# A change to a kernel

A Trainium2 kernel in Tile. Each change is traced through the code before it is run; then its result is given, and at the end why.

## The inputs

From the reference program:

~~~python
D_MODEL = 1024
BATCH = 1
SEQ = 512
DEPTH = 2
GRID_W = 64
CTX_LEN = 256
N_GROUPS = 4
GROUP_W = D_MODEL // N_GROUPS
HEAD_DIM = GROUP_W // 4
SGU_HEADS = 4
SGU_CHUNK = 128
MLSTM_HEADS = 4
MLSTM_CHUNK = 128
QK_CONV = 3
ATT_HEADS = 4
ATT_KV_HEADS = 2
ATT_GROUP = ATT_HEADS // ATT_KV_HEADS
ATT_BLOCK = 128
WINDOW = 128
ROPE_BASE = 10000.0
AXIS_ROT = HEAD_DIM // 2
AXIS_FREQ = AXIS_ROT // 2
POOL_WINDOWS = (2, 4, 8, 16)
POOL_CH = GROUP_W // len(POOL_WINDOWS)
FFN_HIDDEN = -(-(8 * D_MODEL) // (3 * 256)) * 256
EPS = 1e-6
SGU_COLS = 2 * GROUP_W
MLSTM_COLS = 4 * GROUP_W + 4 * MLSTM_HEADS
ATT_Q = ATT_HEADS * HEAD_DIM
ATT_KV = ATT_KV_HEADS * HEAD_DIM
ATT_COLS = ATT_Q + 2 * ATT_KV
POOL_COLS = GROUP_W
OFF_MLSTM = SGU_COLS
OFF_ATT = OFF_MLSTM + MLSTM_COLS
OFF_POOL = OFF_ATT + ATT_COLS
IN_COLS = OFF_POOL + POOL_COLS
kernel_name = 'hybrid_parallel_groups_flow_backbone'
F32 = jnp.float32
_drawn_inputs = setup_inputs
def setup_inputs(seed: int = 0) -> dict:
    key = jax.random.key(seed)
    ks = jax.random.split(key, 19)
    nrm = lambda k, shape, s: jax.random.normal(k, shape, F32) * s
    x = nrm(ks[0], (BATCH, SEQ, D_MODEL), 1.0)
    c = nrm(ks[1], (BATCH, D_MODEL), 1.0)
    ctx = nrm(ks[2], (BATCH, CTX_LEN, D_MODEL), 1.0)
    c_ctx = nrm(ks[3], (D_MODEL,), 1.0)
    w_mod = nrm(ks[4], (DEPTH, D_MODEL, 6 * D_MODEL), 0.5 * D_MODEL ** -0.5)
    b_mod = nrm(ks[5], (DEPTH, 6 * D_MODEL), 0.02)
    norm_g = 1.0 + nrm(ks[6], (DEPTH, 4, D_MODEL), 0.05)
    w_in = nrm(ks[7], (DEPTH, D_MODEL, IN_COLS), D_MODEL ** -0.5)
    w_out = nrm(ks[8], (DEPTH, D_MODEL, D_MODEL), D_MODEL ** -0.5)
    sgu_w = nrm(ks[9], (DEPTH, SGU_HEADS, SGU_CHUNK, SGU_CHUNK), SGU_CHUNK ** -0.5)
    sgu_b = 1.0 + nrm(ks[10], (DEPTH, SGU_HEADS, SGU_CHUNK), 0.05)
    mlstm_conv_w = nrm(ks[11], (DEPTH, QK_CONV, 2 * GROUP_W), QK_CONV ** -0.5)
    f_bias = jnp.linspace(3.0, 6.0, MLSTM_HEADS)
    is_forget = jnp.array([0.0, 1.0, 0.0, 1.0], dtype=F32)
    mlstm_gate_b = nrm(ks[12], (DEPTH, 4, MLSTM_HEADS), 0.1) + is_forget[None, :, None] * f_bias[None, None, :]
    mlstm_norm_g = 1.0 + nrm(ks[13], (DEPTH, GROUP_W), 0.05)
    attn_sink = nrm(ks[14], (DEPTH, ATT_HEADS), 1.0)
    pool_w = nrm(ks[15], (DEPTH, len(POOL_WINDOWS), POOL_CH, POOL_CH), POOL_CH ** -0.5)
    pool_scale = 1.0 + nrm(ks[16], (DEPTH, GROUP_W), 0.1)
    w_ffn_in = nrm(ks[17], (DEPTH, D_MODEL, 2 * FFN_HIDDEN), D_MODEL ** -0.5)
    w_ffn_out = nrm(ks[18], (DEPTH, FFN_HIDDEN, D_MODEL), FFN_HIDDEN ** -0.5)
    return {'x': x, 'c': c, 'ctx': ctx, 'c_ctx': c_ctx, 'w_mod': w_mod, 'b_mod': b_mod, 'norm_g': norm_g,
            'w_in': w_in, 'w_out': w_out, 'sgu_w': sgu_w, 'sgu_b': sgu_b, 'mlstm_conv_w': mlstm_conv_w,
            'mlstm_gate_b': mlstm_gate_b, 'mlstm_norm_g': mlstm_norm_g, 'attn_sink': attn_sink,
            'pool_w': pool_w, 'pool_scale': pool_scale, 'w_ffn_in': w_ffn_in, 'w_ffn_out': w_ffn_out}
def setup_inputs(seed=0):
    import zlib
    import numpy as np
    out = dict(_drawn_inputs(seed))
    spreads = {}
    factors = {}
    for name, (base, spread) in spreads.items():
        noise = np.random.default_rng([zlib.crc32(name.encode()), seed]).standard_normal(out[name].shape)
        drawn = base * np.exp(spread * noise) if base else spread * noise
        out[name] = __import__('jax').numpy.asarray(drawn.astype(out[name].dtype))
    for name, factor in factors.items():
        out[name] = (out[name] * factor).astype(out[name].dtype)
    return out
~~~

## The kernel

This version passes the check below. Parts that the changes do not touch are left out, as marked.

~~~python
import math
from collections import deque
from contextlib import ExitStack
import numpy as np
import concourse.bass as bass
import concourse.tile as tile
from concourse import mybir
from concourse._compat import with_exitstack
F32 = mybir.dt.float32
F32R = mybir.dt.float32r
BF16 = mybir.dt.bfloat16
I32 = mybir.dt.int32
# ... lines 13 to 15 left out
AX = mybir.AxisListType
PSUM = bass.MemoryType.PSUM
P = 128
D = 1024
KT = D // P
NX = 512
NC = 256
# ... lines 23 to 143 left out
class Arena:
# ... lines 145 to 163 left out
    def get(self, name, dtype=F32):
        home = self if self.free else self.other
        self.borrowed += home is not self
        tag = home.free.popleft()
        self.low = min(self.low, len(self.free))
        self.count += 1
        t = self.pool.tile([P, SLOT], dtype, tag=tag, name=f"{name}_{self.key}{self.count}")
        return Slot(home if home.lends else self, tag, t)
class HL:
    def __init__(self, ar, name, nk, n):
        per = max(1, 512 // n)
        self.nk, self.n, self.per = nk, n, per
# ... lines 176 to 190 left out
    def __init__(self, ar, name, nk, n, pad=0):
        per = max(1, SLOT // (n + pad))
# ... lines 193 to 222 left out
class Build:
    def __init__(self, tc, es, I, out, dbg=None):
        self.tc, self.nc, self.I, self.out, self.dbg = tc, tc.nc, I, out, dbg
# ... lines 226 to 243 left out
        self.ar = self.main
        self.modrow = Arena(self.sp, "modrow", 1)
        self.bg = deque()
        self.sums = {}
# ... lines 248 to 253 left out
        self.ph = 0
# ... lines 255 to 270 left out
    def small(self, tag, shape, dtype=F32, bufs=2):
        return self.sp.tile(shape, dtype, tag=tag, name=self.name(tag), bufs=bufs)
# ... lines 273 to 279 left out
        if self.dbg is not None and key in self.dbg:
            self.nc.sync.dma_start(out=self.dbg[key], in_=ap)
    def load_consts(self):
        nc, cp, I = self.nc, self.cp, self.I
# ... lines 284 to 294 left out
        nc, cp, I = self.nc, self.cp, self.I
# ... lines 296 to 302 left out
        self.pe_x = ld("pedge", [P, 2, 16])
        self.pinv = ld("pinv", [P, 2])
# ... lines 305 to 320 left out
    def load_params(self, l, p=None):
        nc, I = self.nc, self.I
        first, p = p is None, p or Stream()
# ... lines 324 to 366 left out
        per = max(1, HALF // m)
# ... lines 368 to 385 left out
        ph, self.ph = self.ph, 7
        ws = [self.weights(src, shape, i < hold) for i, (src, shape) in enumerate(units)]
        self.ph = ph
# ... lines 389 to 409 left out
    def mac3(self, out, lh, ll, rh, rl, first, last, more=False):
        nc = self.nc
        nc.tensor.matmul(out, lh, rh, start=first, stop=False, skip_group_check=more)
        nc.tensor.matmul(out, lh, rl, start=False, stop=False, skip_group_check=more)
        nc.tensor.matmul(out, ll, rh, start=False, stop=last, skip_group_check=more)
    def dense(self, out, w, a, t0, n, w0=0, nk=KT, late=False, ks=None):
        nc = self.nc
        ks = ks or range(nk)
        for i in ks:
            f, z = i == ks[0], i == ks[-1]
            if isinstance(a, Quarters) and n > a.half:
                for q in range(2):
                    c = slice(q * a.half, q * a.half + a.half)
# ... lines 423 to 428 left out
            elif n == 512 and self.fine:
                for q in range(2):
                    c = slice(q * 256, q * 256 + 256)
# ... lines 432 to 447 left out
    def square(self, sq, k, x, n, t0=0, full=None, evac=False):
        nc = self.nc
        if k < 2:
            if t0 == 0:
                s = self.temp("sq", full or n, evac)
                sq.append((s.t, s))
# ... lines 454 to 458 left out
        if k >= (T["acce"] if evac else T["acc"] if self.ar is self.main else T["accc"]):
            sq.append((a, s))
# ... lines 461 to 469 left out
    def rms_end(self, parts, n, norm=False):
# ... lines 471 to 474 left out
        ps = rings[T["xsum" if x else "csum"]]()
        nt = n // P
        one = T["one"]
        if len(parts) == 2 and (one == 3 or one == 1 and norm or one == 2 and not norm):
# ... lines 479 to 482 left out
        for j, (a, _) in enumerate(order):
# ... lines 484 to 486 left out
        for _, s in full:
            if s is not None:
                s.free()
        v = self.small("rmsv", [P, 4])
        y = self.small("rmsy", [P, 4])
        nc.vector.tensor_scalar(out=v[:, 0:nt], in0=ps[:, 0:nt], scalar1=1.0 / D, scalar2=EPS, op0=ALU.mult, op1=ALU.add)
        self.rsqrt(y[:, 0:nt], v[:, 0:nt], f"n{nt}")
        ps = rings[T["xbc" if x else "cbc"]]()
# ... lines 495 to 497 left out
    def modnorm(self, st, h, A, B, t0, n):
        nc = self.nc
        r = self.rms(st.x, t0, n)
        for k in range(KT):
# ... lines 502 to 505 left out
            nc.scalar.activation(hi, tt, AF.Identity, bias=B[:, k:k + 1])
            if T["mnk"][k] == "V":
                nc.vector.scalar_tensor_tensor(out=lo, in0=tt, scalar=B[:, k:k + 1], in1=hi.bitcast(F32), op0=ALU.add, op1=ALU.subtract)
            else:
                nc.scalar.activation(tt, tt, AF.Identity, bias=B[:, k:k + 1])
                nc.gpsimd.tensor_tensor(out=lo, in0=tt, in1=hi.bitcast(F32), op=ALU.subtract)
# ... lines 512 to 524 left out
    def silu_c(self):
        nc = self.nc
        t = self.small("sc", [P, KT, 2], bufs=1)
        nc.scalar.activation(t, self.cc, AF.Tanh, scale=0.5)
        nc.vector.scalar_tensor_tensor(out=t, in0=t, scalar=1.0, in1=self.cc, op0=ALU.add, op1=ALU.mult)
        self.cs = self.cp.tile([P, KT, 32], F32, tag="cs", name="cs")
        nc.gpsimd.memset(self.cs, 0.0)
        nc.vector.tensor_scalar_mul(self.cs[:, :, 0:2], t, 0.5)
    def mods(self, l, parts, p, ahead=False):
# ... lines 534 to 536 left out
        def pair(part, k0, box):
            ps = self.mm() if ahead else self.ms()
            for k in (k0, k0 + 1):
                ws = []
                if ahead:
                    for i in range(2):
                        s = self.main.get("wm")
                        s.free()
                        ws.append(s.t[:, 0:512])
# ... lines 546 to 550 left out
                for i in range(2):
                    o = 64 * (k % 2) + 32 * i
                    nc.tensor.matmul(ps[o:o + 32, :], self.cs[:, k, :], ws[i], start=True, stop=True, tile_position=(0, o))
            if k0 == 0:
                box.append(self.modrow.get("modrow"))
# ... lines 556 to 571 left out
        for part in parts:
            box = []
            for k0 in range(0, KT, 2):
                self.bg.append(lambda part=part, k0=k0, box=box: pair(part, k0, box))
    def mods_sums(self, l, parts, p, streams):
        nc = self.nc
        p.mod = getattr(p, "mod", None) or self.pp.tile([P, 48, 2], F32, tag=f"mod{l}", name=f"mod{l}")
        def pair(part, i, k0, acc):
            raw = self.wr.tile([P, UNIT], F32, tag="wr", name=self.name("wr"))
            c = slice(i * 512, i * 512 + 512)
            nc.sync.dma_start(out=raw.rearrange("p (k c) -> p k c", k=2), in_=self.I["wmod"][l, part, k0:k0 + 2, :, c].rearrange("k p c -> p k c"))
            if k0 == 0:
                acc += [self.main.get("macc") for _ in range(streams)]
            for k in (k0, k0 + 1):
                w = raw[:, (k - k0) * 512:(k - k0) * 512 + 512]
                for s in range(streams):
                    t = acc[s].t[:, 0:512]
                    if k == 0:
                        nc.vector.tensor_scalar(out=t, in0=w, scalar1=self.cs[:, k, s:s + 1], scalar2=1.0, op0=ALU.mult, op1=ALU.mult)
                    else:
                        nc.vector.scalar_tensor_tensor(out=t, in0=w, scalar=self.cs[:, k, s:s + 1], in1=t, op0=ALU.mult, op1=ALU.add)
# ... lines 593 to 602 left out
        for part in parts:
            for i in range(2):
                acc = []
                for k0 in range(0, KT, 2):
                    self.bg.append(lambda part=part, i=i, k0=k0, acc=acc: pair(part, i, k0, acc))
    def mod_col(self, p, l, s, kind):
# ... lines 609 to 615 left out
        elif kind[0] == "G":
# ... lines 617 to 627 left out
    def halved(self, units, a, n, body, hold=0, nk=KT, late=0):
        ph, self.ph = self.ph, 8
        ws = [self.weights(src, shape, hold=i < hold) for i, (src, shape) in enumerate(units)]
        self.ph = ph
# ... lines 632 to 642 left out
    def z_rows(self, l, h, which, c0, c1, n):
        pss = [self.mm() for _ in range(n // P)]
# ... lines 645 to 658 left out
    def conv_silu(self, ps, w, tsc, n, dst, zp=None):
        nc = self.nc
        if zp is None:
            zp = self.conv_pad(n)
            nc.scalar.activation(zp.t[:, 1:n + 1], ps, AF.Copy)
# ... lines 664 to 682 left out
    def layer_norm_heads(self, dst, src, eps, tag):
        nc = self.nc
        st = self.small(f"bs{tag}", [P, 4, 6])
        mv = self.small(f"bm{tag}", [P, 4, 2])
        v = self.small(f"bv{tag}", [P, 4])
        y = self.small(f"by{tag}", [P, 4])
# ... lines 689 to 694 left out
        if T["ln" + tag] == "V":
            for h in range(4):
                nc.vector.tensor_scalar(out=dst[:, h, :], in0=src[:, h, :], scalar1=mv[:, h, 0:1], scalar2=y[:, h:h + 1],
                                        op0=ALU.subtract, op1=ALU.mult)
            return
        b = self.small(f"bb{tag}", [P, 4])
        nc.vector.scalar_tensor_tensor(out=b, in0=mv[:, :, 0], scalar=-1.0, in1=y, op0=ALU.mult, op1=ALU.mult)
        for h in range(4):
            nc.scalar.activation(dst[:, h, :], src[:, h, :], AF.Identity, scale=y[:, h:h + 1], bias=b[:, h:h + 1])
    def rows_a(self, st):
        nc = self.nc
        nch = st.n // P
        st.vaug, st.vaug_slots = [], []
        for c in range(0, nch, 2):
            s = self.ar.get("vaug")
            st.vaug_slots.append(s)
            for j in range(2):
                v = s.t[:, j * 260:j * 260 + 260].rearrange("p (h e) -> p h e", h=4)
                nc.gpsimd.memset(v[:, :, 64:65], 1.0)
                st.vaug.append(v)
        st.g = self.small(f"g{st.key}", [P, nch, 2, 2, 4])
    def rows_a_take(self, st, c, ps, p):
        nc = self.nc
        nc.scalar.activation(st.vaug[c][:, :, 0:64], ps[:, 0:256].rearrange("p (h e) -> p h e", h=4), AF.Copy)
# ... lines 719 to 721 left out
        for c, ps in enumerate(self.z_rows(l, h, "A", 0, WRA, st.n)):
# ... lines 723 to 725 left out
    def in_halves(self, l, st, h, p):
        nc = self.nc
        n = st.n
        st.k = F32T(self.ar, "k", 2, n)
        st.q = F32T(self.ar, "q", 2, n)
# ... lines 731 to 733 left out
        zps = [self.conv_pad(n) for _ in wt]
        for t0 in (0, n // 2):
            for i, w in enumerate(wt):
                ps = self.mm()
                self.dense(ps[:, 0:n // 2], w, h, t0, n // 2, late=i < T["latei"])
                nc.scalar.activation(zps[i].t[:, t0 + 1:t0 + n // 2 + 1], ps[:, 0:n // 2], AF.Copy)
            for c in range(t0 // P, (t0 + n // 2) // P):
                ps = self.mm()
                for k in range(KT):
                    cs = slice(c * P, (c + 1) * P)
                    w = wr[k // 2]
                    self.mac3(ps[:, 0:WRA], h.h[k][:, cs], h.l[k][:, cs], w.h[k % 2], w.l[k % 2], k == 0, k == KT - 1)
# ... lines 746 to 751 left out
    def in_rows_b(self, l, st, h, sgu):
# ... lines 753 to 756 left out
        st.av = F32T(self.ar, "av", nch, 128)
# ... lines 758 to 760 left out
        for c, ps in enumerate(pss):
            nc.scalar.activation(st.av.t[c], ps[:, 0:128], AF.Copy)
# ... lines 763 to 769 left out
        st.q = F32T(self.ar, "q", 2, st.n)
        for i, ps in enumerate(self.z_tiles(l, h, T_Q, st.n)):
            self.conv_silu(ps, p.convw[:, i, :], 0.5, st.n, st.q.t[i])
    def in_k(self, l, st, h, p):
        st.k = F32T(self.ar, "k", 2, st.n)
        for i, ps in enumerate(self.z_tiles(l, h, T_K, st.n)):
# ... lines 776 to 778 left out
        st.o = F32T(self.ar, "o", 2, st.n)
        for i, ps in enumerate(self.z_tiles(l, h, T_O, st.n)):
            nc.scalar.activation(st.o.t[i], ps, AF.Tanh, scale=0.5)
            self.e(T["op1"]).tensor_scalar(out=st.o.t[i], in0=st.o.t[i], scalar1=1.0, scalar2=1.0, op0=ALU.add, op1=ALU.mult)
    def rope(self, ps, n):
        nc = self.nc
        r = self.ar.get("rope")
        sw = self.ar.get("sw")
        for q in range(4):
            nc.scalar.activation(sw.t[32 * q:32 * q + 32, 0:n], ps[32 * (q ^ 1):32 * (q ^ 1) + 32, :], AF.Copy)
# ... lines 789 to 793 left out
    def in_aq(self, l, st, h, rope):
        nc = self.nc
        n = st.n
        per = max(1, 512 // n)
        st.aq_slots = [self.ar.get("aq", F32R) for _ in range(4 // per)]
        st.aq = [st.aq_slots[i // per].t[:, (i % per) * n:(i % per) * n + n] for i in range(4)]
        for i, ps in enumerate(self.z_tiles(l, h, T_AQ, n)):
            s = self.rope(ps, n) if rope else None
            src = s.t[:, 0:n] if rope else ps
            for u in range(2):
                a, b = 64 * u, 64 - 64 * u
                q = st.aq[2 * i + u]
                nc.scalar.activation(q[a:a + 64, :], src[a:a + 64, :], AF.Copy, scale=0.125)
                nc.vector.scalar_tensor_tensor(out=q[b:b + 64, :], in0=src[a:a + 64, :], scalar=0.125,
                                               in1=q[a:a + 64, :].bitcast(F32), op0=ALU.mult, op1=ALU.subtract)
            if rope:
                s.free()
    def in_ak(self, l, st, h, rope):
        nc = self.nc
        n = st.n
        per = max(1, 512 // n)
        st.ak_slots = [self.ar.get("ak", F32R) for _ in range(4 // per)]
        t = [st.ak_slots[i // per].t[:, (i % per) * n:(i % per) * n + n] for i in range(4)]
        st.ak = [(t[0], t[1]), (t[2], t[3])]
        ps, = self.z_tiles(l, h, T_AK, n)
        s = self.rope(ps, n) if rope else None
        src = s.t[:, 0:n] if rope else ps
        for u in range(2):
            a, b = 64 * u, 64 - 64 * u
            kh, kl = st.ak[u]
            nc.scalar.activation(kh[a:a + 64, :], src[a:a + 64, :], AF.Copy)
            nc.scalar.activation(kh[b:b + 64, :], src[a:a + 64, :], AF.Copy)
            for o in (a, b):
                nc.vector.tensor_tensor(out=kl[o:o + 64, :], in0=src[a:a + 64, :], in1=kh[a:a + 64, :].bitcast(F32), op=ALU.subtract)
# ... lines 828 to 832 left out
    def in_u(self, l, st, h):
        n = st.n
        slots = [self.ar.get("u") for _ in range(n // 256)]
        st.u_slots = slots
        st.u = []
# ... lines 838 to 841 left out
        for i, ps in enumerate(self.z_tiles(l, h, T_U, n)):
# ... lines 843 to 853 left out
    def in_pool(self, l, st, h):
        nc = self.nc
        n = st.n
        st.pz = []
        for ps in self.z_tiles(l, h, T_PL, n):
            s = self.ar.get("pz")
            nc.gpsimd.memset(s.t[:, 0:8], 0.0)
            nc.gpsimd.memset(s.t[:, n + 8:n + 16], 0.0)
            nc.scalar.activation(s.t[:, 8:n + 8], ps, AF.Copy)
            st.pz.append(s)
            yield
    def all(self, steps):
        for _ in steps:
            pass
    def mix_tile(self, st, i):
        if i not in st.mixt:
            pair = HL(self.ar, f"mix{i // 2}", 2, st.n)
            st.mixp.append(pair)
# ... lines 872 to 875 left out
        st.mixt, st.mixp = {}, []
# ... lines 877 to 881 left out
        st.mix = Stream()
        st.mix.h = [st.mixt[i][0] for i in range(KT)]
        st.mix.l = [st.mixt[i][1] for i in range(KT)]
        st.mix.free = lambda: [x.free() for x in st.mixp]
# ... lines 886 to 909 left out
    def pool(self, st, p):
        nc = self.nc
        n = st.n
        for i in range(2):
            z = st.pz[i].t
            s2 = self.ar.get("s2")
            add = lambda o, a, b: nc.gpsimd.tensor_tensor(out=o, in0=a, in1=b, op=ALU.add)
            if i == 0:
                add(s2.t[:, 7:n + 9], z[:, 6:n + 8], z[:, 7:n + 9])
                s4 = self.ar.get("s4")
                add(s4.t[64:P, 8:n + 8], s2.t[64:P, 7:n + 7], s2.t[64:P, 9:n + 9])
                lo_s, hi_s, others = s2, s4, []
            else:
                add(s2.t[:, 1:n + 15], z[:, 0:n + 14], z[:, 1:n + 15])
                s4 = self.ar.get("s4")
                add(s4.t[:, 2:n + 14], s2.t[:, 1:n + 13], s2.t[:, 3:n + 15])
                s8 = s2
                add(s8.t[:, 4:n + 12], s4.t[:, 2:n + 10], s4.t[:, 6:n + 14])
                add(s4.t[64:P, 8:n + 8], s8.t[64:P, 4:n + 4], s8.t[64:P, 12:n + 12])
                lo_s, hi_s = s8, s4
# ... lines 930 to 941 stand in the diff
            s2.free()
            s4.free()
            hi, lo = self.mix_tile(st, 6 + i)
            nc.scalar.activation(hi, ps[:, 0:n], AF.Copy, scale=p.psc[:, i:i + 1])
            nc.vector.scalar_tensor_tensor(out=lo, in0=ps[:, 0:n], scalar=p.psc[:, i:i + 1], in1=hi.bitcast(F32), op0=ALU.mult, op1=ALU.subtract)
            st.pz[i].free()
    def attention(self, st, ctx, p, local, ring=None):
        nc = self.nc
        ring = ring or self.mx
        n = st.n
        nb = n // P
        for j in range(nb):
            lo_b, hi_b = (max(0, j - 1), min(nb, j + 2)) if local else (0, 0)
            nl = (hi_b - lo_b) * P
            qs = slice(j * P, (j + 1) * P)
            probs = []
            pb_slots = [self.ar.get("pb") for _ in range(2)]
            for h in range(4):
                kh, kl = ctx.ak[h // 2]
                pc = ring()
                nc.tensor.matmul(pc[:, 0:NC], st.aq[h][:, qs], kh, start=True, stop=False)
                nc.tensor.matmul(pc[:, 0:NC], st.aq[h][:, qs], kl, start=False, stop=True)
                mxs = self.small("mxs", [P, 8], bufs=4)
                nc.vector.tensor_reduce(out=mxs[:, 0:1], in_=pc[:, 0:NC], axis=AX.X, op=ALU.max, negate=True)
                if local:
                    kh, kl = st.ak[h // 2]
                    ks = slice(lo_b * P, hi_b * P)
                    pl = ring()
                    nc.tensor.matmul(pl[:, 0:nl], st.aq[h][:, qs], kh[:, ks], start=True, stop=False)
                    nc.tensor.matmul(pl[:, 0:nl], st.aq[h][:, qs], kl[:, ks], start=False, stop=False)
                    edges = [(b, m) for b, m in ((j - 1, 0), (j + 1, 1)) if lo_b <= b < hi_b]
                    for b, m in edges:
                        o = (b - lo_b) * P
                        nc.tensor.matmul(pl[:, o:o + P], self.identb, self.band[:, m, :], start=False, stop=(b, m) == edges[-1])
                    nc.vector.tensor_reduce(out=mxs[:, 1:2], in_=pl[:, 0:nl], axis=AX.X, op=ALU.max, negate=True)
                    nc.vector.scalar_tensor_tensor(out=mxs[:, 2:3], in0=mxs[:, 0:1], scalar=mxs[:, 1:2], in1=p.nsink[:, h:h + 1], op0=ALU.min, op1=ALU.min)
                else:
                    nc.vector.tensor_tensor(out=mxs[:, 2:3], in0=mxs[:, 0:1], in1=p.nsink[:, h:h + 1], op=ALU.min)
                nm = mxs[:, 2:3]
                pb = pb_slots[h // 2].t[:, (h % 2) * NC:(h % 2) * NC + NC]
                nc.scalar.activation(pb, pc[:, 0:NC], AF.Exp, bias=nm, accum_out=mxs[:, 3:4])
                nc.scalar.activation(mxs[:, 4:5], p.sink[:, h:h + 1], AF.Exp, bias=nm)
                if local:
                    pa_s = self.ar.get("pa")
                    pa = pa_s.t[:, 0:nl]
                    nc.scalar.activation(pa, pl[:, 0:nl], AF.Exp, bias=nm, accum_out=mxs[:, 5:6])
                    nc.vector.scalar_tensor_tensor(out=mxs[:, 6:7], in0=mxs[:, 3:4], scalar=mxs[:, 4:5], in1=mxs[:, 5:6], op0=ALU.add, op1=ALU.add)
                else:
                    pa_s = pa = None
                    nc.vector.tensor_tensor(out=mxs[:, 6:7], in0=mxs[:, 3:4], in1=mxs[:, 4:5], op=ALU.add)
                nc.vector.reciprocal(mxs[:, 7:8], mxs[:, 6:7])
                self.scale(T["pb"], pb, pb, mxs[:, 7:8])
                if local:
                    self.scale(T["pa"], pa, pa, mxs[:, 7:8])
                probs.append((pa_s, pa, pb))
            blocks = [(ctx, b, "b", b) for b in range(NC // P)] + [(st, b, "a", b - lo_b) for b in range(lo_b, hi_b)]
            po = self.mx()
            for i0 in range(0, len(blocks), 2):
                grp = blocks[i0:i0 + 2]
                w = 2 * P * len(grp)
                pts = []
                for kv in range(2):
                    pt = self.mx()
                    for i, (_, _, w_, o) in enumerate(grp):
# ... lines 1006 to 1009 left out
                    s = self.ar.get("pt")
                    self.copy(s.t[:, 0:w], pt[:, 0:w])
                    pts.append(s)
                for i, (stream, b, _, _) in enumerate(grp):
# ... lines 1014 to 1021 left out
            for s in pb_slots:
# ... lines 1023 to 1029 left out
        if local:
# ... lines 1031 to 1033 left out
    def copy(self, out, in_):
        self.cpy_i += 1
        if T["cpy"][self.cpy_i % len(T["cpy"])] == "A":
            self.nc.scalar.activation(out, in_, AF.Copy)
        else:
            self.nc.vector.tensor_copy(out, in_)
    def gates(self, st, states_only):
# ... lines 1041 to 1043 left out
        sm = lambda tag, shape, dt=F32: self.small(f"{tag}{key}", shape, dt, bufs=1)
# ... lines 1045 to 1048 left out
        nc.scalar.activation(e, e, AF.Exp, scale=-1.0)
# ... lines 1050 to 1058 left out
        gs = self.ar.get("gs")
# ... lines 1060 to 1062 left out
        ps = self.mx()
        pb = ps[:, 0:8 * nch].rearrange("p (c d h) -> p c d h", c=nch, d=2)
        for d in range(2):
            nc.tensor.matmul(pb[:, :, d, :], self.tri[:, d, :], lf[:, :, d, 0:4], start=True, stop=True)
        st.b = sm("b", shp)
        nc.vector.tensor_copy(st.b, pb)
        nc.vector.tensor_tensor(out=ap[:, :, :, 0:4], in0=li, in1=st.b, op=ALU.subtract)
        st.a = ap
# ... lines 1071 to 1073 left out
        rows = self.ar.get("rows")
        nc.scalar.activation(rows.t[0:64, 0:n], pr[0:64, 0:n], AF.Copy)
# ... lines 1076 to 1080 left out
        m = self.ar.get("m")
# ... lines 1082 to 1084 left out
        mend = self.small("mend" + key, [64, 1])
# ... lines 1086 to 1089 left out
        for j in range(nch):
            for d in range(2):
                c = j if d == 0 else nch - 1 - j
                r = slice(32 * d, 32 * d + 4)
# ... lines 1094 to 1099 left out
        st.mend = mend
        iv = rows
        for c in range(nch):
            nc.scalar.activation(iv.t[0:64, c * P:(c + 1) * P], m.t[0:64, c * P:(c + 1) * P], AF.Exp, scale=-1.0, bias=mp[:, c:c + 1])
# ... lines 1104 to 1106 left out
        for d in range(2):
            e_ = P - 1 if d == 0 else 0
            for hh in range(2):
                o = (2 * d + hh) * nch
                nc.tensor.matmul(pd[:, o:o + nch], selF[0:64, 2 * d + hh, :], iv3[:, :, e_], start=True, stop=True)
        st.dec = sm("dec", [P, 2, 2, nch])
        nc.vector.tensor_copy(st.dec.rearrange("p d h c -> p (d h c)"), pd[:, 0:4 * nch])
        if states_only:
# ... lines 1115 to 1124 left out
            nc.scalar.activation(w, w, AF.Exp)
# ... lines 1126 to 1133 left out
        st.em = sm("em", shp)
        nc.vector.tensor_tensor(out=st.em, in0=pm[:, 0:8 * nch].rearrange("p (c d h) -> p c d h", c=nch, d=2), in1=st.b, op=ALU.add)
        nc.scalar.activation(st.em, st.em, AF.Exp, scale=-1.0)
        rs = []
        for src in (m, iv):
            s = self.ar.get("rs", F32R)
            nc.scalar.activation(s.t[0:64, 0:n], src.t[0:64, 0:n], AF.Copy)
            nc.vector.tensor_tensor(out=s.t[64:P, 0:n], in0=src.t[0:64, 0:n], in1=s.t[0:64, 0:n].bitcast(F32), op=ALU.subtract)
            rs.append(s)
        rows.free()
        m.free()
        st.dm = [F32T(self.ar, "dm", 4, n) for _ in range(2)]
        for d in range(2):
            for h in range(4):
# ... lines 1148 to 1150 left out
                for c in range(nch):
                    cs = slice(c * P, (c + 1) * P)
                    nc.scalar.activation(st.dm[d].t[h][:, cs], pm[:, cs], AF.Exp, bias=ap[:, c, d, h:h + 1])
        gs.free()
        st.w = lambda c, d, h: st.dm[d].t[h][:, c * P + (P - 1 if d == 0 else 0):c * P + (P if d == 0 else 1)]
        st.qi = [F32T(self.ar, "qi", 2, n) for _ in range(2)]
        for d in range(2):
            for hh in range(2):
                pi = self.mx()
                nc.tensor.matmul(pi[:, 0:n], self.selI[:, 2 * d + hh, :], rs[1].t[:, 0:n], start=True, stop=True)
                nc.vector.tensor_tensor(out=st.qi[d].t[hh], in0=pi[:, 0:n], in1=st.q.t[hh], op=ALU.mult)
# ... lines 1162 to 1166 left out
        st.kr = F32T(self.ar, "kr", n // P, 256)
# ... lines 1168 to 1170 left out
                for i in range(2):
                    c = 2 * c2 + j
                    nc.tensor.transpose(ps[:, (2 * j + i) * P:(2 * j + i + 1) * P], st.k.t[i][:, c * P:(c + 1) * P], self.ident)
            self.copy(st.kr.slots[c2].t[:, 0:512], ps)
    def state_update(self, st, c, d, first):
        nc = self.nc
        kw = self.ar.temp("kw", 256)
        k3 = st.kr.t[c].rearrange("p (h e) -> p h e", h=4)
        w3 = kw.t[:, 0:256].rearrange("p (h e) -> p h e", h=4)
        for h in range(4):
            self.scale(T["kw"], w3[:, h, :], k3[:, h, :], st.w(c, d, h))
        ps = self.mx()
        p3 = ps[:, 0:130].rearrange("p (u e) -> p u e", u=2)
        for h in range(4):
            r = 64 * (h % 2)
            nc.tensor.matmul(p3[r:r + 64, h // 2, :], w3[:, h, :], st.vaug[c][:, h, :], start=True, stop=True, tile_position=(0, r))
        kw.free()
# ... lines 1188 to 1207 stand in the diff
            for d in range(2):
                self.state_update(st, j if d == 0 else nch - 1 - j, d, j == 0)
        st.k.free()
        st.kr.free()
        for s in st.vaug_slots:
            s.free()
    def mlstm(self, st, p, fresh, keep):
        nc = self.nc
        n = st.n
        nch = n // P
        kws = {}
        ends = {0: range(nch if keep else nch - 1), 1: range(nch if keep else nch - 1)}
        for d in range(2):
            for j in ends[d]:
                c = j if d == 0 else nch - 1 - j
                kws[c, d] = self.ar.get("kw") if (j % 2 == 0) else kws[(c - 1 if d == 0 else c + 1), d]
                k3 = st.kr.t[c].rearrange("p (h e) -> p h e", h=4)
                w3 = kws[c, d].t[:, (j % 2) * 256:(j % 2) * 256 + 256].rearrange("p (h e) -> p h e", h=4)
# ... lines 1226 to 1228 left out
        for h in range(4):
            r = slice(64 * (h % 2), 64 * (h % 2) + 64)
            ps = self.mx()
            for c in range(nch):
                cs = slice(c * P, (c + 1) * P)
                nc.tensor.matmul(ps[:, cs], st.k.t[h // 2][r, cs], st.q.t[h // 2][r, cs], start=True, stop=True)
            for d in range(2):
                nc.vector.tensor_tensor(out=st.dm[d].t[h], in0=ps[:, 0:n], in1=st.dm[d].t[h], op=ALU.mult)
        for x in (st.q, st.k, st.kr):
            x.free()
        hs = F32T(self.ar, "hs", nch, 256)
        done, turn = set(), []
        for j in range(nch):
            yield
            for d in range(2):
                c = j if d == 0 else nch - 1 - j
                cs = slice(c * P, (c + 1) * P)
                zero = fresh and j == 0
                ps = self.mx()
                ph = ps[:, 0:260].rearrange("p (h e) -> p h e", h=4)
# ... lines 1249 to 1257 stand in the diff
                    w3 = kws[c, d, "v"]
                    for h in range(4):
                        r = 64 * (h % 2)
                        nc.tensor.matmul(p3[r:r + 64, h // 2, :], w3[:, h, :], st.vaug[c][:, h, :], start=True, stop=True, tile_position=(0, r))
                    self.new_state(st, c, d, p3, zero)
                    if j % 2 == 1 or j == len(ends[d]) - 1:
                        kws[c, d].free()
                dn = self.small("dn", [P, 4], bufs=4)
                nc.vector.tensor_tensor(out=dn, in0=ph[:, :, 64], in1=st.em[:, c, d, :], op=ALU.max)
                nc.vector.scalar_tensor_tensor(out=dn, in0=ph[:, :, 64], scalar=-1.0, in1=dn, op0=ALU.mult, op1=ALU.max)
                nc.vector.reciprocal(dn, dn)
                rb = dn.unsqueeze(2).to_broadcast([P, 4, 64])
                h3 = hs.t[c].rearrange("p (h e) -> p h e", h=4)
                if c not in done:
                    done.add(c)
                    nc.vector.tensor_tensor(out=h3, in0=ph[:, :, 0:64], in1=rb, op=ALU.mult)
                    continue
                t = self.ar.temp("ht", 256)
                t3 = t.t[:, 0:256].rearrange("p (h e) -> p h e", h=4)
                nc.vector.tensor_tensor(out=t3, in0=ph[:, :, 0:64], in1=rb, op=ALU.mult)
# ... lines 1278 to 1281 left out
                turn.append(lambda t=t, cs=cs: self.mlstm_out(st, p, t, cs))
        turn.pop()()
        hs.free()
        for d in range(2):
            st.dm[d].free()
            st.qi[d].free()
# ... lines 1288 to 1290 left out
    def mlstm_out(self, st, p, t, cs):
# ... lines 1292 to 1295 left out
        for i in range(2):
            o = st.o.t[i][:, cs]
            nc.vector.scalar_tensor_tensor(out=o, in0=pt[:, i * P:(i + 1) * P], scalar=p.mng[:, i:i + 1], in1=o, op0=ALU.mult, op1=ALU.mult)
            hi, lo = self.mix_tile(st, 2 + i)
            self.split(hi[:, cs], lo[:, cs], o, eng=self.e(T["mixs"]))
        t.free()
    def evac_y(self, y, m, ps, t0, n, sq, first, last, full=None):
        nc = self.nc
        yt = y.t[m][:, t0:t0 + n]
        if first and T["evac"][m % len(T["evac"])] == "V":
            nc.vector.tensor_copy(yt, ps)
        elif first:
            nc.scalar.activation(yt, ps, AF.Copy)
# ... lines 1309 to 1312 left out
    def out_proj(self, l, st, G, whole=KT, hold=0, then=None, between=None, after=None):
# ... lines 1314 to 1325 left out
        if whole < KT:
            body = lambda i, ps, t0: self.evac_y(y, whole + i, ps, t0, n // 2, sq, True, True, n)
            mark = self.halved([(self.I["wo"][l, m], (KT, P)) for m in range(whole, KT)], st.mix, n, body, hold)
            self.ends(st, y, G, sq, mark, then, st.mix.free, after)
# ... lines 1330 to 1333 left out
    def ends(self, st, y, G, sq, mark, then, free, after):
        n = st.n // 2
        second = sq[2 + (len(sq) - 2) // 2:]
        del sq[2 + (len(sq) - 2) // 2:]
        with self.urgent(mark):
            self.residual(st, y, G, 0, n, sq)
            then(0, n)
        free()
        mark = self.tc.cur_priority
        if after:
            after()
        sq += second
        with self.urgent(mark):
            self.residual(st, y, G, n, n, sq)
            then(n, n)
# ... lines 1349 to 1357 left out
    def strassen_rhs(self, h):
# ... lines 1359 to 1362 left out
        tt = lambda c, o, a, b, op=ALU.subtract: self.e(c).tensor_tensor(out=o, in0=a, in1=b, op=op)
        for i in range(KT // 4):
            x = []
            for q, (b, c) in enumerate(zip((b11, b12, b22, b21), T["sre"])):
                s = self.ar.get("sx")
                x.append(s)
# ... lines 1369 to 1383 left out
    def form_sums(self, engines, first, second, both):
        a11, a12, a21, a22 = first[:, 0:512], first[:, 512:1024], second[:, 0:512], second[:, 512:1024]
        s2, s1 = both[:, 0:512], both[:, 512:1024]
        tt = lambda i, o, a, b, op=ALU.subtract: self.e(engines[i]).tensor_tensor(out=o, in0=a, in1=b, op=op)
# ... lines 1388 to 1397 left out
    def weight_sums(self, l, js):
        nc = self.nc
        def task(j):
            first, second, both = self.raw_unit(self.I["wfi"][l, j, 0]), self.raw_unit(self.I["wfi"][l, j, 1]), self.raw_unit()
            self.form_sums(T["sap"], first, second, both)()
# ... lines 1403 to 1406 left out
            nc.sync.dma_start(out=d[:, 1, 4:8], in_=v(first[:, 512:1024]))
        self.bg2.extend(lambda j=j: task(j) for j in js)
    def strassen_pair(self, l, j, h, rhs, g, jj):
        nc = self.nc
        n = h.half
        first = self.raw_unit(self.I["wfi"][l, j, 0])
# ... lines 1413 to 1418 left out
        else:
# ... lines 1420 to 1422 left out
            then = self.form_sums(T["sad"], first, second, both)
            last, s3, s4 = second[:, 512:1024], second[:, 0:512], first[:, 512:1024]
        lhs = [first[:, 0:512], first[:, 512:1024], both[:, 0:512], both[:, 512:1024], s3, s4, last]
# ... lines 1426 to 1431 left out
        for i in range(7):
# ... lines 1433 to 1441 left out
            ps, first = [(z, True), (y, True), (z, False), (w, True), (z, False), (w, False), (z, False)][i]
            for k in range(KT // 2):
                c = slice(k * P, k * P + P)
                self.mac3(ps[:, 0:n], hi[:, c], lo[:, c], rhs[i].h[k], rhs[i].l[k], first and k == 0, k == KT // 2 - 1, not first)
            if i == 0:
                nc.scalar.activation(p1, z[:, 0:n], AF.Copy, scale=0.5)
            elif i == 1:
                nc.vector.scalar_tensor_tensor(out=c1t[:, 0:n], in0=y[:, 0:n], scalar=0.5, in1=p1, op0=ALU.mult, op1=ALU.add)
            elif i == 2:
                nc.scalar.activation(q, z[:, 0:n], AF.Copy, scale=0.5)
            elif i == 3:
                nc.scalar.activation(p5t, w[:, 0:n], AF.Copy)
            elif i == 4:
                nc.vector.tensor_tensor(out=c2t, in0=z[:, 0:n], in1=p5t, op=ALU.add)
                p5.free()
            elif i == 5:
# ... lines 1458 to 1472 left out
    def ffn_tiles(self, l, y, g, j0, j1, whole, n, sq, first, end, ring):
        for m in range(whole):
            w = self.weights(*self.ffo(l, m, j0, j1), ring=None if end else self.wq)
            ps = ring()
            self.dense(ps[:, 0:n], w, g, 0, n, nk=j1 - j0)
            self.evac_y(y, m, ps[:, 0:n], 0, n, sq, first, end)
            yield
    def ffn_seven(self, l, st, h, G, chunks, first, hold, last, hold2, then, between, after):
# ... lines 1481 to 1486 left out
        def body(i, ps, t0):
            pair.append(ps)
# ... lines 1489 to 1491 left out
        self.halved([win(j, u) for j in range(first) for u in range(2)], h, n, body, hold, late=T["latef"])
        if between:
            between()
        for j in range(first, j1):
# ... lines 1496 to 1500 left out
        st.src = self.dr.tile([P, KT, n], F32, tag=f"xs{l}", name=f"xs{l}")
# ... lines 1502 to 1504 left out
        sums, rhs = self.strassen_rhs(h)
        y = F32T(self.ar, "y", KT, n)
        for ci, (k0, k1) in enumerate(rest):
            outs = self.ffn_tiles(l, y, g, j0, j1, KT, n, sq, ci == 0, False, self.mx)
            ahead = 0 if ci else T["fco"]
            for _ in range(ahead):
# ... lines 1511 to 1513 left out
            for i, _ in enumerate(self.strassen_tiles(l, k0, k1, h, rhs, gn)):
# ... lines 1515 to 1528 left out
        self.ends(st, y, G, sq, mark, then, g.free, after)
        y.free()
    def ffn(self, l, st, h, G, chunks, first=0, hold=0, last=0, hold2=0, then=None, between=None, after=None):
# ... lines 1532 to 1535 left out
        per = 2 if st.n == NC else 1
        win = lambda j, u: (self.I["wfi"][l, j, u], (KT, P))
        for ci, (j0, j1) in enumerate(chunks):
            g = HL(self.ar, "g", j1 - j0, n)
            j = j0
            if first and j == 0:
                pair = []
                def body(i, ps, t0):
                    pair.append(ps)
# ... lines 1545 to 1547 left out
                self.halved([win(j, u) for j in range(first) for u in range(2)], h, n, body, hold, late=T["latef"])
                if between:
                    between()
                j = first
# ... lines 1552 to 1576 left out
            if end and then:
                body = lambda i, ps, t0: self.evac_y(y, whole + i, ps, t0, n // 2, sq, False, True, n)
                mark = self.halved([self.ffo(l, m, j0, j1) for m in range(whole, KT)], g, n, body, hold2, nk=nk)
                self.ends(st, y, G, sq, mark, then, g.free, after)
# ... lines 1581 to 1591 left out
        st = Stream()
        st.key, st.n, st.src, st.ar = key, n, src, ar
        st.m0 = None
# ... lines 1595 to 1598 left out
        st.xs = F32T(st.ar, "x", KT, st.n)
        st.x = st.xs.t
        per = KT // len(st.xs.slots)
# ... lines 1602 to 1605 left out
        st.xs = None
    def ctx_norm(self, l, C, p):
        self.load_x(C, C.src)
        h = HL(self.ar, "h", KT, NC)
        self.modnorm(C, h, self.mod_col(p, l, 1, "Aa"), self.mod_col(p, l, 1, "Ba"), 0, NC)
# ... lines 1611 to 1624 left out
    def ring(self, c):
        return {"m": self.mm, "x": self.mx}[c]
    def order(self, names, l, st, C, h, p, ring, extra):
        x = st is not C
        self.new_mix(st)
        gens = {"m": lambda: self.mlstm(st, p, not x, not x), "u": lambda: self.in_u(l, st, h), "p": lambda: self.in_pool(l, st, h),
                "a": lambda: self.attention(st, C, p, x, ring)}
# ... lines 1632 to 1638 left out
        if not x:
            need.update(N="X", G="AX")
            assert names[0] == "A"
        ts = names.split()
        for i, t in enumerate(ts):
            before = [x[0] for x in ts[:i]]
            assert all(x in before for x in need.get(t[0], "")), t
# ... lines 1646 to 1649 left out
        for t in ts:
            if t[0] in gens:
                for _ in range(int(t[1])):
# ... lines 1653 to 1660 left out
    def run(self):
        nc, I = self.nc, self.I
        main, side = self.main, self.side
        self.load_consts()
        X, C = self.stream("X", NX, I["xT"], main), self.stream("C", NC, I["cT"], side)
# ... lines 1666 to 1672 left out
        self.ar = side
        def then():
            self.load_x(X, X.src)
# ... lines 1676 to 1678 left out
        C.h = self.ctx_norm(0, C, p)
        def norm():
            self.ar = main
            X.h = HL(self.ar, "hx", KT, NX)
            self.modnorm(X, X.h, self.mod_col(p, 0, 0, "Aa"), self.mod_col(p, 0, 0, "Ba"), 0, NX)
            self.drop_x(X)
            self.ar = side
        self.new_states()
        self.order(T["c0"], 0, C, C, C.h, p, self.ring(T["rc"]), {"X": then, "N": norm})
        hx = X.h
        self.ph = 0
        self.ar = main
        X.m0 = C.mend
        self.ph = 1
# ... lines 1693 to 1700 left out
        def norm_ctx():
            self.ar = side
            X.hf = HL(self.ar, "hf", KT, NC)
            self.modnorm(C, X.hf, self.mod_col(p, 0, 1, "Af"), self.mod_col(p, 0, 1, "Bf"), 0, NC)
# ... lines 1705 to 1708 left out
        self.order(T["l0"], 0, X, C, hx, p, self.ring(T["r0"]), {"F": lambda: self.flush(T["left"]), "C": ctx_all, "c": flush_ctx, "n": norm_ctx})
        h = X.hf
        self.flush()
        self.ar = side
# ... lines 1713 to 1719 left out
        self.ph = 2
        finish = self.ffn(0, C, h, self.mod_col(p, 0, 1, "Gf"), T["fcc"])
        self.flush()
        self.ar = main
# ... lines 1724 to 1741 left out
        self.layer_end(0, X, p, pn, norm, proj, mix)
        self.flush_sums()
        p = pn
        hx = X.h
        self.drop_x(X)
        X.m0 = C.mend
        self.ph = 5
        if 0 in T["strassen"]:
            self.queue_sums(1, "pre_l1")
        self.order(T["l1"], 1, X, C, hx, p, self.ring(T["r1"]), {})
# ... lines 1752 to 1754 left out
        self.layer_end(1, X, p)
    def layer_end(self, l, X, p, pn=None, norm=None, proj=None, mix=None):
# ... lines 1757 to 1759 left out
        def next_norm(t0, n):
            if l in T["strassen"]:
                if not h:
                    h.append(Quarters(self.ar, "hf", KT, NX))
                self.modnorm(X, h[0], A, B, t0, n)
                return
            if not h:
                h.append(HL(self.ar, "hf", KT, NX))
            self.modnorm(X, h[0], A, B, t0, n)
# ... lines 1769 to 1776 left out
        self.ph = 3 if l == 0 else 6
        self.flush_sums()
        at(0)
        self.out_proj(l, X, self.mod_col(p, l, 0, "Ga"), T[f"whole{l}"], T[f"ohold{l}"], next_norm, lambda: at(1), after)
        def ahead():
            self.prefetch(self.first_units(l + 1)[0:T["nahead"]], 4)
        def then(t0, n):
            if pn is None:
                for k in range(KT):
                    nc.sync.dma_start(out=self.out[:, k, t0:t0 + n], in_=X.x[k][:, t0:t0 + n])
                return
            if t0 == 0:
                self.flush()
                X.h = HL(self.ar, "hx", KT, NX)
                X.src = self.dr.tile([P, KT, NX], F32, tag="x1", name="x1")
                self.nA, self.nB = self.mod_col(pn, l + 1, 0, "Aa"), self.mod_col(pn, l + 1, 0, "Ba")
            self.modnorm(X, X.h, self.nA, self.nB, t0, n)
            for k in range(KT):
                nc.sync.dma_start(out=X.src[:, k, t0:t0 + n], in_=X.x[k][:, t0:t0 + n])
        self.ph = 4
# ... lines 1797 to 1811 left out
    row = np.repeat(np.arange(rows, dtype=np.float32), 64)
# ... lines 1813 to 1850 left out
    row = lambda idx: w_in[:, :, idx].reshape(L, KT, P, len(idx)).transpose(0, 2, 1, 3)
# ... lines 1852 to 1887 left out
~~~

## The check

Each version is built for the chip and then run in the instruction-level simulator with its race detector on. The run must end, and the outputs must be finite and agree with the reference within bounds. A version can fail by a data race, a semaphore race, a deadlock, NaN or inf, wrong values, a read of memory that it has not written, or a refusal by the build. The simulator fills memory that was never written with NaN and refuses most reads of bytes that still belong to an earlier tile. Tile gives a tile its slot at its first write; tiles of one tag take their slots in the order in which the code first writes them, while other ready work may be reordered; a deadlock over slots is found when the kernel is built.

## Change 1, to the kernel above

~~~diff
--- before.py
+++ after.py
@@ -930,12 +930,12 @@
             d = self.ar.get("pd")
             o = d.t[:, 0:n]
             zc = z[:, 8:n + 8]
-            for r, s in ((0, lo_s), (64, hi_s)):
-                q = slice(r, r + 64)
-                nc.vector.scalar_tensor_tensor(out=o[q, :], in0=s.t[q, 8:n + 8], scalar=self.pinv[q, i:i + 1], in1=zc[q, :], op0=ALU.mult, op1=ALU.subtract)
-                for e, a in ((0, 0), (8, n - 8)):
-                    nc.vector.tensor_tensor(out=o[q, a:a + 8], in0=s.t[q, 8 + a:16 + a], in1=self.pe_x[q, i, e:e + 8], op=ALU.mult)
-                    nc.vector.tensor_tensor(out=o[q, a:a + 8], in0=o[q, a:a + 8], in1=zc[q, a:a + 8], op=ALU.subtract)
+            nc.scalar.activation(hi_s.t[0:64, 8:n + 8], lo_s.t[0:64, 8:n + 8], AF.Copy)
+            sc = hi_s.t[:, 8:n + 8]
+            nc.vector.scalar_tensor_tensor(out=o, in0=sc, scalar=self.pinv[:, i:i + 1], in1=zc, op0=ALU.mult, op1=ALU.subtract)
+            ends = lambda x: x.rearrange("p (a b) -> p a b", b=8)[:, ::n // 8 - 1, :]
+            nc.vector.tensor_tensor(out=ends(o), in0=ends(sc), in1=self.pe_x[:, i].rearrange("p (a b) -> p a b", b=8), op=ALU.mult)
+            nc.vector.tensor_tensor(out=ends(o), in0=ends(o), in1=ends(zc), op=ALU.subtract)
             ps = self.mx()
             nc.tensor.matmul(ps[:, 0:n], p.poolw[:, i, :], o, start=True, stop=True)
             d.free()
@@ -1188,20 +1188,14 @@
         self.new_state(st, c, d, p3, first)
     def new_state(self, st, c, d, p3, first):
         nc, C = self.nc, self.C[d]
-        for u in range(2):
-            r = slice(64 * u, 64 * u + 64)
-            if first:
-                nc.vector.tensor_copy(C[r, :, u, :], p3[r, :, :])
-            else:
-                for hh in range(2):
-                    nc.vector.scalar_tensor_tensor(out=C[r, hh, u, :], in0=C[r, hh, u, :], scalar=st.dec[r, d, hh, c:c + 1], in1=p3[r, hh, :],
-                                                   op0=ALU.mult, op1=ALU.add)
+        if first:
+            nc.vector.tensor_copy(C, p3)
+            return
+        for hh in range(2):
+            nc.vector.scalar_tensor_tensor(out=C[:, hh, :], in0=C[:, hh, :], scalar=st.dec[:, d, hh, c:c + 1], in1=p3[:, hh, :],
+                                           op0=ALU.mult, op1=ALU.add)
     def new_states(self):
-        self.C = []
-        for d in range(2):
-            t = self.small(f"C{d}", [P, 2, 2, 65], bufs=1)
-            self.nc.gpsimd.memset(t, 0.0)
-            self.C.append(t)
+        self.C = [self.small(f"C{d}", [P, 2, 65], bufs=1) for d in range(2)]
     def mlstm_states(self, st):
         nch = st.n // P
         for j in range(nch):
@@ -1249,9 +1243,9 @@
                 for h in range(4):
                     nc.tensor.matmul(ph[:, h, :], st.dm[d].t[h][:, cs], st.vaug[c][:, h, :], start=h == 0, stop=zero and h == 3)
                 if not zero:
-                    for hh in range(2):
-                        nc.tensor.matmul(ps[:, hh * 130:hh * 130 + 130], st.qi[d].t[hh][:, cs], self.C[d][:, hh].rearrange("p u e -> p (u e)"),
-                                         start=False, stop=hh == 1)
+                    for h in range(4):
+                        r = slice(64 * (h % 2), 64 * (h % 2) + 64)
+                        nc.tensor.matmul(ph[:, h, :], st.qi[d].t[h // 2][r, cs], self.C[d][r, h // 2, :], start=False, stop=h == 3)
                 if j in ends[d]:
                     pc = self.mx()
                     p3 = pc[:, 0:130].rearrange("p (u e) -> p u e", u=2)
~~~

### Trace

1. The hunks.
- `pool`: the loop over partition halves goes. A new ScalarE copy moves `lo_s.t[0:64, 8:n + 8]` into `hi_s.t[0:64, 8:n + 8]`. One 128-partition `scalar_tensor_tensor` follows, then two `tensor_tensor` ops on `ends(...)` views of `o`, `sc` and `zc`. Slots `pd`, `s2`, `s4`, `pz`; constants `pinv`, `pe_x`.
- `new_state`: `C` is updated on 128 partitions at once, one copy or two `scalar_tensor_tensor` ops.
- `new_states`: tags `C0`, `C1` shrink from `[P, 2, 2, 65]` to `[P, 2, 65]`, `bufs=1`. The memset goes.
- `mlstm`: two K=128, N=130 matmuls become four K=64, N=65 matmuls into `ph[:, h, :]` of one `self.mx()` tile, with operands on partitions 0:64 or 64:128.

2. `pool`, data in `sc`. For i=0, `lo_s, hi_s = s2, s4`. `s2` is written on columns 7:n+9 on all partitions, and `s4` on `[64:P, 8:n + 8]` only. The copy reads written columns of `s2` and fills partitions 0:64 of `s4`, so `sc` is fully written.
For i=1, `lo_s = s8` (the `s2` slot, columns 4:n+12 written) and `hi_s = s4`. The copy overwrites `s4[0:64, 8:n+8]`, which `add(s8.t[:, 4:n + 12], s4.t[:, 2:n + 10], ...)` reads. That add also produces the `s8` the copy reads, so the copy has to follow it.
Afterwards partitions 0:64 hold the low window and 64:128 the high window, the same pairing as `((0, lo_s), (64, hi_s))`.

3. `ends`. For n=512, the view is `[P, 64, 8]` and the step is 63, picking a=0 and a=63, columns 0:8 and 504:512. For n=256 the step is 31, picking a=0 and a=31, columns 0:8 and 248:256.
`self.pe_x[:, i]` has 16 columns and becomes `[P, 2, 8]`, matching the old `(e, a)` pairs (0, 0) and (8, n−8). The largest step is 504 elements, inside one row. All SBUF inputs start on partition 0. The in-place subtract maps each element onto itself. The pool hunk computes the old values.

4. Who writes `C` before its first read, now that the memset is gone? `run` calls `self.new_states()` and then `order(T["c0"], 0, C, C, ...)`. There `x` is False, so `mlstm(st, p, True, True)`.
At j=0, `zero` is True and the read of `C` is skipped. `0 in ends[d]`, so `self.new_state(st, c, d, p3, zero)` runs `tensor_copy(C, p3)`.
`p3` is fully written: h=0,2 on partitions 0:64 and h=1,3 on 64:128, for u = h//2 = 0 and 1. Source and destination are both `[P, 2, 65]`.
In `mlstm_states`, `j == 0` is passed as `first`, so the copy comes first again. The layer-1 context calls stand in lines left out. On the printed paths nothing reads `C` unwritten.

5. The decay update. The old code used `C[r, hh, u, :]` with `st.dec[r, d, hh, c:c + 1]` and `p3[r, hh, :]` for both halves r. The new code uses the same scalar and input over all partitions. Only `p3` lies in PSUM, so one tensor input comes from PSUM, and both SBUF operands start at partition 0. The update is equal to the old one.

6. The arithmetic of the new matmuls. The old `C[:, hh]` was block diagonal. Output columns hh·130 + u·65 received the sum over partitions 64u:64u+64 only, which is head 2hh+u.
The new matmul for head h contracts over `r = 64*(h%2)` with `qi[d].t[h // 2][r, cs]` and `C[d][r, h // 2, :]`, writing columns 65h:65h+65. The sums agree.
Both operands start at the same partition, 0 or 64.

7. The written-bits. The first group has `start=h == 0`: h=0 clears the bank's bits on all four quadrants, and h=1..3 overwrite their columns and set their bits. The four new matmuls carry `start=False` and add onto columns 0:260, all with bits set. `stop=h == 3` closes the group. In program order the accumulation is right.

8. Row tiles and banks. `ph` is `ps[:, 0:260]`, 1040 bytes per partition, inside one 2 KiB bank of one tile. For the context stream at j=1, d=0, c=1, the new matmuls are:
- h=0: partitions 0:64, columns 0:65.
- h=1: partitions 64:128, columns 65:130.
- h=2: partitions 0:64, columns 130:195.
- h=3: partitions 64:128, columns 195:260.

The Trainium skill, "TensorE: Matmul & The Clock Gate", states that the row of the tile position follows the operands' start partition, and that matmuls in distinct row groups run at the same time, starting a few nanoseconds apart. So h=0 and h=1 sit in different row tiles and overlap. Each writes 128 output partitions, all four quadrants of the same bank.

9. Does anything separate them? They are neighbours on TensorE, with no instruction of another engine between them. Their columns are disjoint, so no data dependency joins h=0 to h=1. Tile gives two TensorE instructions queue order only.
The Trainium skill, "PSUM — Partial Sum Buffer", states that different row tiles must not access one bank at the same time and that software has to synchronise them. It records a collision error from four fp32 columns upward; these matmuls write 65. It also says a different address in the same bank and quadrant still collides. In-order start and end of matmuls does not remove the overlap.

10. The passing code keeps row tiles apart. In the q·k loop, `r = slice(64 * (h % 2), ...)` is followed by `ps = self.mx()` inside the `h` loop, so each head has its own tile. The state matmuls with `tile_position=(0, r)` differ in column tile and write disjoint partitions, which is permitted. The replaced matmuls used all 128 rows. The new loop alone, among the printed lines, puts two row tiles into one bank and quadrant.

11. When it is met. For the context in layer 0, nch=2: j=0 skips the block, and j=1 runs it for d=0 and d=1. For X, `fresh` is False, so all eight (j, d) trips run it, up to j=3. The pairs (0,1), (1,2) and (2,3) conflict on every such trip.

12. Space falls by 260 bytes per partition for each `C` tag. No new slots or PSUM tiles are taken, so a new slot cycle is unlikely.

13. Weighing. The pool hunk, the removal of the memset and the state update close on their own lines, and the values are right if the matmuls run one after another. The fault that remains is the unsynchronised writes from alternating row tiles into the bank of `ps`, first at layer 0, context, j=1. The printed lines do not show whether the builder refuses this pattern earlier. The forecast is a PSUM bank conflict reported as a data race.

Verdict before the run: it fails with a data race (chance of passing: 24 in 100).

### Result

The version failed with a data race.

~~~text
PsumBankConflict: PSUM bank conflict (core 0): PE WRITE(mx_211_1649) and the earlier PE WRITE(mx_211_1649) both use PSUM bank 6, partitions 0-31, and nothing orders them: the earlier instruction is PE instruction #726 and engine PE is only synchronized with PE instructions through #712. PSUM collision: two Tensor Engine matmuls from different row tiles (stationary operands at SBUF partitions 0 and 64, tiling mode 64x128) write the same PSUM bank quadrant (partitions 0-127 and 0-127) without ordering. The PE array runs different row tiles of one tiling mode concurrently; on trn2 this is NRT error 1004 (PSUM_COLLISION) at 4 or more fp32 columns per matmul and silently wrong sums at 1-2 columns.
Prior Instruction I-1654 :  PE Matmult out=[dt.float32@mx_211_1649_set:[[512, 128], [1, 65]]] in=[dt.float32@C0_25_362_set:[[130, 64], [1, 65]], dt.float32@qi0_c66_1527_set+128:[[528, 64], [1, 128]]] start_tensor_calc=False stop_tensor_calc=False tile_size=(64, 128) tile_position=(0, 0) 
Current Instruction I-1655 :  PE Matmult out=[dt.float32@mx_211_1649_set+65:[[512, 128], [1, 65]]] in=[dt.float32@C0_25_362_set+8320:[[130, 64], [1, 65]], dt.float32@qi0_c66_1527_set+33920:[[528, 64], [1, 128]]] start_tensor_calc=False stop_tensor_calc=False tile_size=(64, 128) tile_position=(64, 0) 
~~~

## Trying a fix

Steps 8 and 9 of the trace found it: I-1654 (`C0` at partition 0) and I-1655 (partition 64) are heads 0 and 1, both writing `mx_211_1649` in bank 6, at columns 0 and 65, from row tiles (0, 0) and (64, 0). Each row tile needs its own PSUM tile.

~~~diff
--- before.py
+++ after.py
@@ -1239,12 +1239,11 @@
                 cs = slice(c * P, (c + 1) * P)
                 zero = fresh and j == 0
-                ps = self.mx()
-                ph = ps[:, 0:260].rearrange("p (h e) -> p h e", h=4)
+                phs = [self.mx()[:, 0:130].rearrange("p (g e) -> p g e", g=2) for _ in range(2)]
                 for h in range(4):
-                    nc.tensor.matmul(ph[:, h, :], st.dm[d].t[h][:, cs], st.vaug[c][:, h, :], start=h == 0, stop=zero and h == 3)
+                    nc.tensor.matmul(phs[h % 2][:, h // 2, :], st.dm[d].t[h][:, cs], st.vaug[c][:, h, :], start=h < 2, stop=zero and h > 1)
                 if not zero:
                     for h in range(4):
                         r = slice(64 * (h % 2), 64 * (h % 2) + 64)
-                        nc.tensor.matmul(ph[:, h, :], st.qi[d].t[h // 2][r, cs], self.C[d][r, h // 2, :], start=False, stop=h == 3)
+                        nc.tensor.matmul(phs[h % 2][:, h // 2, :], st.qi[d].t[h // 2][r, cs], self.C[d][r, h // 2, :], start=False, stop=h > 1)
                 if j in ends[d]:
                     pc = self.mx()
@@ -1258,6 +1257,9 @@
                         kws[c, d].free()
                 dn = self.small("dn", [P, 4], bufs=4)
-                nc.vector.tensor_tensor(out=dn, in0=ph[:, :, 64], in1=st.em[:, c, d, :], op=ALU.max)
-                nc.vector.scalar_tensor_tensor(out=dn, in0=ph[:, :, 64], scalar=-1.0, in1=dn, op0=ALU.mult, op1=ALU.max)
+                em = st.em[:, c, d, :].rearrange("p (g u) -> p g u", u=2)
+                for u in range(2):
+                    du = dn[:, 2 * u:2 * u + 2]
+                    nc.vector.tensor_tensor(out=du, in0=phs[u][:, :, 64], in1=em[:, :, u], op=ALU.max)
+                    nc.vector.scalar_tensor_tensor(out=du, in0=phs[u][:, :, 64], scalar=-1.0, in1=du, op0=ALU.mult, op1=ALU.max)
                 nc.vector.reciprocal(dn, dn)
                 rb = dn.unsqueeze(2).to_broadcast([P, 4, 64])
@@ -1265,9 +1267,13 @@
                 if c not in done:
                     done.add(c)
-                    nc.vector.tensor_tensor(out=h3, in0=ph[:, :, 0:64], in1=rb, op=ALU.mult)
+                    hv = h3.rearrange("p (g u) e -> p g u e", u=2)
+                    for u in range(2):
+                        nc.vector.tensor_tensor(out=hv[:, :, u, :], in0=phs[u][:, :, 0:64], in1=rb[:, 2 * u:2 * u + 2, :], op=ALU.mult)
                     continue
                 t = self.ar.temp("ht", 256)
                 t3 = t.t[:, 0:256].rearrange("p (h e) -> p h e", h=4)
-                nc.vector.tensor_tensor(out=t3, in0=ph[:, :, 0:64], in1=rb, op=ALU.mult)
+                tv = t3.rearrange("p (g u) e -> p g u e", u=2)
+                for u in range(2):
+                    nc.vector.tensor_tensor(out=tv[:, :, u, :], in0=phs[u][:, :, 0:64], in1=rb[:, 2 * u:2 * u + 2, :], op=ALU.mult)
                 nc.vector.tensor_tensor(out=h3, in0=h3, in1=t3, op=ALU.add)
                 self.layer_norm_heads(t3, h3, EPS, "m")
~~~

Heads 0 and 2 now share one bank and row tile 0, heads 1 and 3 another bank and row tile 64. Each bank has its own starting matmul, and the divisions follow the same parity. Each trip takes one more `mx` tile, three at most with `pc`; the depth of that ring is not printed, so a slot deadlock is the main risk. Left-out lines that use `ph` or `dn` are a smaller one. A pass is likely. Chance of passing: 80 in 100.

The patched version passed the check.

The pass confirms that the row-tile pair was the fault and that the compact state gives accepted values; the pool hunk was not run alone. It was not run on a chip. The patch cures the fault and keeps the row tiles free to overlap. It takes one more PSUM tile per trip and splits each VectorE instruction that reads `ph` in two by parity: four in the code, three on any one trip. The count "three at most with `pc`" covers the printed allocations only; the `pt` of `mlstm_out` is allocated in left-out lines, so its ring is not shown.

## Why change 1 failed

The Trainium skill, "PSUM — Partial Sum Buffer", and the message state one rule: matmuls from different row tiles of one tiling mode must not write one bank and quadrant unless something orders them, and disjoint columns do not help. A chip would be harmed too. Before the change, the matmuls ran over all 128 rows against a block-diagonal `C`, whose zeros kept the heads apart, so no second row tile wrote into the bank of `ps`.

The trace in hindsight. Steps 8 and 9 decided it. The reported pair fits step 11's trip j=1, d=0, c=1; the context stream is likely, as the message does not name it. One number is false: step 12 says 260 bytes, but each `C` tile falls from 260 to 130 fp32 elements, which is 520 bytes per partition before padding; nothing else rests on it. The doubt in step 13 is settled: the build did not refuse the pattern, and the simulator reported it. The patched version keeps the `pool` hunk, the missing memset, the state update and the K=64 matmuls, and its pass agrees with steps 2 to 6. Step 7's group, with all four heads in one bank, was split in two and stays untested as written. Step 4 left the layer-1 context calls open, since their lines are left out, and steps 4 and 11 rest on the unseen order `T["c0"]`.

To carry over. When a 128-row matmul is split into matmuls whose operands start at different partitions, such as 0 and 64, check where each one writes: matmuls from different row tiles that write the same PSUM bank and quadrant, with nothing but queue order between them, can collide even on disjoint columns. Give each row tile its own PSUM tile, or order the writes.
